# A change to a kernel

A Trainium2 kernel in Tile. Each change is traced through the code before it is run; then its result is given, and at the end why.

## The inputs

From the reference program:

~~~python
D_MODEL = 2048
BATCH = 1
SEQ = 256
DEPTH = 2
CONV_DIM = D_MODEL // 2
CONV_WIDTH = 31
NSA_HEADS = 16
NSA_HEAD_DIM = 64
NSA_KV_HEADS = 4
NSA_GROUP = NSA_HEADS // NSA_KV_HEADS
N_BRANCH = 3
CMP_LEN = 32
CMP_STRIDE = 16
CMP_HIDDEN = 2 * NSA_HEAD_DIM
SEL_LEN = 64
SEL_TOPK = 16
WINDOW = 512
Q_BLOCK = 128
FORCE_BONUS = 1e3
NEG_INF = -1e30
POOL_WINDOWS = (2, 4, 8, 16)
POOL_GROUPS = len(POOL_WINDOWS)
POOL_DIM = D_MODEL // POOL_GROUPS
D_FF = 4 * D_MODEL
EPS = 1e-6
Q_COLS = NSA_HEADS * NSA_HEAD_DIM
KV_COLS = NSA_KV_HEADS * NSA_HEAD_DIM
GATE_COLS = NSA_HEADS * N_BRANCH
IN_COLS = 2 * CONV_DIM + Q_COLS + 2 * N_BRANCH * KV_COLS + GATE_COLS
N_EVEN = (DEPTH + 1) // 2
N_ODD = DEPTH // 2
kernel_name = "hybrid_conv_nsa_pool_block"
_drawn_inputs = setup_inputs
def setup_inputs(seed: int = 0) -> dict:
    key = jax.random.key(seed)
    ks = jax.random.split(key, 24)
    nrm = lambda k, shape, s: jax.random.normal(k, shape, jnp.float32) * s
    dh = NSA_HEAD_DIM
    return {
        "x": nrm(ks[0], (BATCH, SEQ, D_MODEL), 1.0),
        "mix_norm": 1.0 + nrm(ks[1], (DEPTH, D_MODEL), 0.02),
        "mlp_norm": 1.0 + nrm(ks[2], (DEPTH, D_MODEL), 0.02),
        "w_mlp_in": nrm(ks[3], (DEPTH, D_MODEL, D_FF), D_MODEL ** -0.5),
        "w_mlp_out": nrm(ks[4], (DEPTH, D_FF, D_MODEL), D_FF ** -0.5),
        "w_in": nrm(ks[5], (N_EVEN, D_MODEL, IN_COLS), D_MODEL ** -0.5),
        "w_out": nrm(ks[6], (N_EVEN, D_MODEL, D_MODEL), D_MODEL ** -0.5),
        "conv_w": nrm(ks[7], (N_EVEN, CONV_WIDTH, CONV_DIM), CONV_WIDTH ** -0.5),
        "conv_b": nrm(ks[8], (N_EVEN, CONV_DIM), 0.01),
        "conv_ln_g": 1.0 + nrm(ks[9], (N_EVEN, CONV_DIM), 0.02),
        "conv_ln_b": nrm(ks[10], (N_EVEN, CONV_DIM), 0.01),
        "cmp_pos_k": nrm(ks[11], (N_EVEN, CMP_LEN, dh), 0.1),
        "cmp_pos_v": nrm(ks[12], (N_EVEN, CMP_LEN, dh), 0.1),
        "cmp_k_w1": nrm(ks[13], (N_EVEN, CMP_LEN * dh, CMP_HIDDEN), (CMP_LEN * dh) ** -0.5),
        "cmp_k_w2": nrm(ks[14], (N_EVEN, CMP_HIDDEN, dh), CMP_HIDDEN ** -0.5),
        "cmp_v_w1": nrm(ks[15], (N_EVEN, CMP_LEN * dh, CMP_HIDDEN), (CMP_LEN * dh) ** -0.5),
        "cmp_v_w2": nrm(ks[16], (N_EVEN, CMP_HIDDEN, dh), CMP_HIDDEN ** -0.5),
        "pool_w": nrm(ks[17], (N_ODD, POOL_GROUPS, POOL_DIM, POOL_DIM), POOL_DIM ** -0.5),
        "pool_scale": 1.0 + nrm(ks[18], (N_ODD, D_MODEL), 0.02),
        "final_norm": 1.0 + nrm(ks[19], (D_MODEL,), 0.02),
    }
def setup_inputs(seed=0):
    import zlib
    import numpy as np
    out = dict(_drawn_inputs(seed))
    spreads = {}
    factors = {'mix_norm': 3.814,
     'conv_b': 20.045,
     'conv_ln_g': 22.73,
     'conv_ln_b': 52.198,
     'cmp_pos_k': 8.0,
     'pool_scale': 17.466,
     'final_norm': 8.496,
     'mlp_norm': 7.187,
     'cmp_pos_v': 7.582}
    for name, (base, spread) in spreads.items():
        noise = np.random.default_rng([zlib.crc32(name.encode()), seed]).standard_normal(out[name].shape)
        drawn = base * np.exp(spread * noise) if base else spread * noise
        out[name] = __import__('jax').numpy.asarray(drawn.astype(out[name].dtype))
    for name, factor in factors.items():
        out[name] = (out[name] * factor).astype(out[name].dtype)
    return out
~~~

## The kernel

This version passes the check below. Parts that the changes do not touch are left out, as marked.

~~~python
from contextlib import ExitStack
import numpy as np
import concourse.bass as bass
import concourse.tile as tile
from concourse import mybir
from concourse._compat import with_exitstack
F32 = mybir.dt.float32
F32R = mybir.dt.float32r
AF = mybir.ActivationFunctionType
ALU = mybir.AluOpType
AX = mybir.AxisListType.X
PSUM = bass.MemoryType.PSUM
P = 128
S = 256
D = 2048
FF = 8192
KT = D // P
CONV = 1024
CW = 31
HEADS = 16
DH = 64
NCMP = 15
EPS = 1e-6
NEG = -1e30
AHEAD_DMA = 2
AHEAD_SPLIT = 2
RAW_BUFS = 3
PLAIN = 3
WARM = 4
RATE_GLU, RATE_KV, RATE_Q, RATE_O = 1.5, 1.3, 2.2, 1.5
W_BUFS = 3
O_ORDER = ((0, 0), (1, 0), (0, 1), (1, 1), (2, 0), (2, 1), (3, 0), (3, 1))
V_MIX0, V_MIX1, V_MLP0, V_MLP1, V_CB, V_LNG, V_LNB, V_PK, V_PV, V_PS, V_GF = 0, 16, 32, 48, 64, 72, 80, 88, 104, 120, 136
POOL_W = (2, 4, 8, 16)
class Weights:
    def __init__(self, tc, nc, pool, src, n):
        self.nc, self.pool, self.src, self.n = nc, pool, src, n
        self.raw, self.parts = {}, {}
        self.loaded = self.split = self.used = 0
        self.done, self.cut, self.lead, self.work = 0.0, 2, 0, self.pieces()
    def load(self, pieces=1):
        t = self.pool.tile([P, D], F32, tag="raw", bufs=RAW_BUFS, name="wraw")
        n = D // pieces
        for i in range(pieces):
            self.nc.sync.dma_start(t[:, i * n:(i + 1) * n], self.src[self.loaded, :, i * n:(i + 1) * n])
            yield
        self.raw[self.loaded] = t
        self.loaded += 1
    def load_to(self, k):
        while self.loaded <= min(k, self.n - 1):
            for _ in self.load():
                pass
    def pieces(self):
        nc = self.nc
        while self.split < self.n:
            if self.split >= PLAIN:
                raw = self.raw.pop(self.split)
                hi = self.pool.tile([P, D], F32R, tag="whi", bufs=W_BUFS, name="whi")
                lo = self.pool.tile([P, D], F32R, tag="wlo", bufs=W_BUFS, name="wlo")
# ... lines 60 to 73 left out
    def advance(self, k):
        while self.split < self.n and self.split + self.done < k:
            next(self.work)
    def quarter(self, q):
        self.advance(self.used + AHEAD_SPLIT - 1 + (q + 1) / 4)
    def next(self, k=4):
        u = self.used
        self.used += 1
        self.load_to(u + AHEAD_SPLIT + AHEAD_DMA)
        self.advance(u + AHEAD_SPLIT + self.lead)
        parts = (self.raw.pop(u),) if u < PLAIN else self.parts.pop(u)
        return [t.rearrange("p (k f) -> p k f", k=k) for t in parts]
@with_exitstack
def trunk(ctx: ExitStack, tc: tile.TileContext, a: dict, out: bass.AP, dump: dict | None = None):
# ... lines 88 to 90 left out
    const = ctx.enter_context(tc.tile_pool(name="const", bufs=1, side="left"))
    wpool = ctx.enter_context(tc.tile_pool(name="wpool", bufs=1, side="left"))
    act = ctx.enter_context(tc.tile_pool(name="act", bufs=1, side="left"))
    mm = nc.tensor.matmul
    W = Weights(tc, nc, wpool, a["ws"], a["ws"].shape[0])
    xraw = act.tile([P, KT, S], F32, tag="xr", bufs=1, name="xraw")
    vec = const.tile([P, a["vec"].shape[1]], F32, name="vec")
# ... lines 98 to 105 left out
    ident = const.tile([P, P], F32, name="ident")
    nc.scalar.dma_start(ident, a["ident"])
    identr = const.tile([P, P], F32R, name="identr")
    neg_half = const.tile([P, 2], F32, name="neg_half")
    nc.vector.memset(neg_half, -0.5)
    onesm = const.tile([P, P], F32, name="onesm")
    nc.vector.memset(onesm, 1.0 / CONV)
    def rms(ss, scale=1.0 / D):
        ms = const.tile([P, 2], F32, tag="ms", bufs=2, name="ms")
        nc.vector.tensor_scalar(ms, ss, scale, EPS, op0=ALU.mult, op1=ALU.add)
        r = const.tile([P, 2], F32, tag="r", bufs=2, name="r")
        nc.gpsimd.tensor_tensor(r, ms, neg_half, op=ALU.pow)
        return r
    def transpose(out, src):
        n = src.shape[0]
        nc.tensor.transpose(out, src, ident[0:n, 0:n])
    def split_evac(hi, lo, src):
        nc.scalar.activation(hi, src, AF.Copy)
        nc.vector.tensor_sub(lo, src, hi.bitcast(F32))
    xT = [None] * 4
    x = None
    def split_x_tile(dt, g0):
        if dt % 4 == 0:
            xT[dt // 4] = act.tile([P, 4, 512], F32R, tag="xT", bufs=4, name="xT")
        t, g = xT[dt // 4][:, dt % 4], vec[:, g0 + dt:g0 + dt + 1]
        nc.scalar.activation(t[:, 0:256], x[:, dt], AF.Copy, scale=g)
        nc.vector.scalar_tensor_tensor(t[:, 256:512], x[:, dt], g, t[:, 0:256].bitcast(F32),
                                       op0=ALU.mult, op1=ALU.subtract)
    with ExitStack() as mx:
        mix = mx.enter_context(tc.tile_pool(name="mix", bufs=1, side="right", reuse_waits="tile"))
        ps1 = mx.enter_context(ExitStack())
        ps = ps1.enter_context(tc.tile_pool(name="ps1", bufs=1, space=PSUM, reuse_waits="tile"))
        def acc1(n=256, dt=F32):
            return ps.tile([P, 512], dt, tag="acc", bufs=8, name="acc")[:, 0:n]
        zeros = mix.tile([P, 512], F32, tag="p", bufs=3, name="zeros")
# ... lines 141 to 143 left out
        def token_sum(src, out):
            for tok in range(2):
                mm(out[:, tok:tok + 1], src[:, tok * P:(tok + 1) * P], onesm[:, 0:1], start=(tok == 0), stop=True,
                   skip_group_check=True)
        def to_rows(src, t, out):
            for tok in range(2):
                transpose(t[:, tok * P:(tok + 1) * P], src[:, tok:tok + 1].to_broadcast([P, P]))
            nc.scalar.activation(out, t, AF.Copy)
        x32 = [mix.tile([P, 8, S], F32, tag="q8", bufs=2, name="x32") for _ in range(2)]
        sqt = mix.tile([P, 2, 4, S], F32, tag="e8", bufs=1, name="sq", padded_shape=[P, 2, 5, S])
# ... lines 154 to 165 left out
        r0 = const.tile([P, 2], F32, name="r0")
        rbc = mix.tile([P, S], F32, name="rbc")
        pss = acc1(2)
        def start_steps():
            yield lambda: token_sum(sq[0][:, 0], pss)
            yield lambda: nc.vector.tensor_copy(r0, rms(pss, CONV / D))
            yield lambda: None
            yield lambda: to_rows(r0, acc1(), rbc)
        for j in range(4):
            xT[j] = act.tile([P, 4, 512], F32R, tag="xT", bufs=4, name="xT")
            split_evac(xT[j][:, :, 0:256], xT[j][:, :, 256:512], x32[j // 2][:, 4 * (j % 2):4 * (j % 2) + 4])
        cw = const.tile([P, 8, CW], F32, name="cw")
# ... lines 178 to 181 left out
        def pump(n):
            nonlocal conv, credit
            credit = min(credit + n, 1000 if n > 100 else 24)
            while conv is not None and credit >= 1:
                what = next(conv, "end")
                if what == "end":
                    conv = None
                elif what == "wait":
                    return
                credit -= 1
        def beside(q):
            W.quarter(q)
            pump(rate)
            if steps:
                steps.pop(0)()
        def unit_cols(acc):
            w = W.next(16)
            for u in range(4):
                X = xT[u]
                for k in range(4):
                    kk_ = 4 * u + k
                    st, sp = kk_ == 0, kk_ == 15
                    if len(w) == 1:
                        mm(acc, w[0][:, kk_], x32[kk_ // 8][:, kk_ % 8], start=st, stop=sp)
                    else:
                        hi, lo = w
                        mm(acc, hi[:, kk_], X[:, k, 0:256], start=st, stop=False)
                        mm(acc, hi[:, kk_], X[:, k, 256:512], start=False, stop=False)
                        mm(acc, lo[:, kk_], X[:, k, 0:256], start=False, stop=sp)
                beside(u)
        def mm3_toks(acc, X, k, hi, lo, tok, first, last):
            xh, xl = X[:, k, tok * P:(tok + 1) * P], X[:, k, 256 + tok * P:256 + (tok + 1) * P]
            mm(acc, xh, hi, start=first, stop=False)
            mm(acc, xh, lo, start=False, stop=False)
            mm(acc, xl, hi, start=False, stop=last)
        ctile = act.tile([P, 8 * 286 + 8 * 256], F32, tag="xr", bufs=1, name="ctile")
# ... lines 218 to 221 left out
        csum = mix.tile([P, S], F32, name="csum")
# ... lines 223 to 243 left out
        def glu(ct, acc):
            sg = mix.tile([P, 256], F32, tag="row", bufs=4, name="sg")
            nc.vector.tensor_mul(sg, acc, rbc)
            nc.scalar.activation(sg, sg, AF.Sigmoid)
            nc.vector.tensor_mul(sg, sg, rbc)
            return sg
# ... lines 250 to 261 left out
        for i in range(2):
            t = mix.tile([P, KT, P], F32, tag="q8", bufs=2, name="w1")
            nc.gpsimd.dma_start(t, a["cmp_w1"][i])
            w1.append(t)
        w2 = const.tile([P, 2, P], F32, name="w2")
        nc.gpsimd.dma_start(w2, a["cmp_w2"])
        wgl = []
        for i in range(2):
            t = mix.tile([P, 512], F32, tag="tt", bufs=3, name="wgl")[:, 0:384]
            nc.gpsimd.dma_start(t, a["wgl"][:, i * 384:(i + 1) * 384])
            wgl.append(t.rearrange("p (k f) -> p k f", k=8))
        kk = mix.tile([P, 2, 5, 256], F32, tag="e8", bufs=1, name="kk")
        nc.gpsimd.memset(kk[:, :, 4], 0.0)
        for pr, v0 in enumerate((V_PK, V_PV)):
            nc.scalar.activation(kk[:, pr, 4, 0:32:2], vec[:, v0:v0 + 16], AF.Copy)
        def normed(acc, name):
            t = mix.tile([P, 256], F32, tag="row", bufs=4, name=name)
            nc.vector.tensor_mul(t, acc, rbc)
            return t
        for pr in range(2):
            for i in range(2):
# ... lines 283 to 285 left out
                for s in range(2):
                    src = t[64 * s:64 * s + 64]
                    nc.scalar.activation(kk[0:64, pr, 2 * i + s], src, AF.Copy)
                    nc.scalar.activation(kk[64:128, pr, 2 * i + s, 0:255], src[:, 1:256], AF.Copy)
        kk2 = mix.tile([P, 2, 2, 2, 256], F32R, name="kk2")
        klo = mix.tile([P, 2, 2, 256], F32R, name="klo")
        v = mix.tile([P, 2, 2, 256], F32, name="v")
        def keys_values(br):
            for i in range(2):
# ... lines 295 to 297 left out
                hi = mix.tile([P, 256], F32R, tag="row", bufs=4, name="khi")
                split_evac(hi, klo[:, i, br], t)
                for h in range(2):
                    for o in range(2):
                        nc.scalar.activation(kk2[64 * o:64 * o + 64, i, h, br], t[64 * h:64 * h + 64], AF.Copy)
            accs = [acc1() for _ in range(2)]
            for u in range(2):
                hi, lo = W.next(8)
                for tok in range(2):
                    for k in range(8):
                        mm3_toks(accs[tok], xT[2 * u + k // 4], k % 4, hi[:, k], lo[:, k], tok,
                                 u == 0 and k == 0, u == 1 and k == 7)
                        if k % 4 == 3:
                            beside(2 * tok + k // 4)
            for tok in range(2):
                nc.scalar.activation(v[:, br, tok], accs[tok], AF.Copy, scale=r0[:, tok:tok + 1])
        hid = mix.tile([P, 2, 4, 16], F32, name="hid")
        wg = [None]
        def hidden_steps(i):
            pc = []
            def product(k0):
                if k0 == 0:
                    pc.append(acc1(75))
                for k in range(k0, k0 + 4):
                    mm(pc[0], w1[i][:, k], kk[:, i, :, 2 * k:2 * k + 225:16], start=(k == 0), stop=(k == KT - 1))
            def silu():
                pb = const.tile([P, 1], F32, tag="pb", bufs=2, name="pb")
                nc.vector.tensor_copy(pb, pc[0][:, 60:61])
                hz = const.tile([P, 4, 15], F32, tag="hz", bufs=2, name="hz")
                nc.vector.tensor_scalar(hz.rearrange("p g n -> p (g n)"), pc[0][:, 0:60], pb, None, op0=ALU.add)
                hs = const.tile([P, 4, 15], F32, tag="hs", bufs=2, name="hs")
                nc.scalar.activation(hs, hz, AF.Sigmoid)
                nc.gpsimd.memset(hid[:, i, :, 15:16], 0.0)
                nc.vector.tensor_mul(hid[:, i, :, 0:15], hz, hs)
            return [lambda k0=k0: product(k0) for k0 in range(0, KT, 4)] + [silu]
        def split_gates():
            w = mix.tile([P, KT, P], F32R, tag="q8", bufs=2, name="wg")
            wg[0] = w
            for i in range(2):
                k = slice(8 * i, 8 * i + 8)
                nc.scalar.activation(w[:, k, 48:64], wgl[i][:, :, 0:16], AF.Copy, scale=0.0)
                split_evac(w[:, k, 0:48], w[:, k, 64:112], wgl[i])
        kcT = mix.tile([P, 2, 2, 2, 16], F32R, name="kcT")
        vb = mix.tile([P, 4, 4, 64], F32, name="vb")
        def cmp_keys():
            pc = acc1(64)
            mm(pc, w2[:, 0], hid[:, 0].rearrange("p g n -> p (g n)"), start=True, stop=True)
            kc = pc.rearrange("p (m h n) -> p m h n", m=2, h=2)
            nc.scalar.activation(kcT[:, :, :, 0], kc, AF.Copy)
            nc.scalar.activation(kcT[:, :, :, 1], kc, AF.Copy, scale=0.0)
            for half in range(2):
                b = slice(64 * half, 64 * half + 64)
                nc.vector.tensor_sub(kcT[b, :, half, 1], kc[b, :, half], kcT[b, :, half, 0].bitcast(F32))
        hv = mix.tile([P, 4, 4, 32], F32, tag="p", bufs=3, name="hv")
        nc.gpsimd.memset(hv, 0.0)
        nc.gpsimd.memset(vb, 0.0)
        def cmp_vals():
            for r in range(4):
                nc.scalar.activation(hv[:, :, r, 0:16], hid[:, 1], AF.Copy)
        def cmp_vals2():
            pc = acc1()
            for g in range(4):
                mm(pc[:, g * 64:(g + 1) * 64], hv[:, g].rearrange("p r n -> p (r n)"), w2[:, 1, 0:64],
                   start=True, stop=True)
            for r in range(4):
                nc.scalar.activation(vb[32 * r:32 * r + 32, :, r], pc[32 * r:32 * r + 32].rearrange(
                    "p (g d) -> p g d", g=4), AF.Copy)
        nop = lambda: None
        steps += [nop, nop] + hidden_steps(0) + hidden_steps(1) + [split_gates, cmp_keys,
                                                                   cmp_vals, nop, nop, cmp_vals2]
        keys_values(0)
        keys_values(1)
        assert not steps
        gates = mix.tile([P, 2, HEADS, 3], F32, name="gates")
# ... lines 372 to 376 left out
        gT = mix.tile([P, 256], F32, tag="row", bufs=4, name="gT")
        nc.scalar.activation(gT[0:112], pg, AF.Copy)
        pgt = [None]
        def gates_1():
            pgt = bank("T")[:, 0:224].rearrange("p (t c) -> p t c", t=2)
            for tok in range(2):
                transpose(pgt[:, tok], gT[0:112, tok * P:(tok + 1) * P])
            g = gates.rearrange("p t h b -> p t (h b)")
            nc.scalar.activation(g, pgt[:, :, 64:112], AF.Copy)
            nc.vector.tensor_add(g, g, pgt[:, :, 0:48])
            for tok in range(2):
                nc.scalar.activation(g[:, tok], g[:, tok], AF.Sigmoid, scale=r0[:, tok:tok + 1])
        masks = const.tile([P, P + 33], F32, name="masks")
        nc.gpsimd.dma_start(masks, a["masks"])
        cmaskr = const.tile([P, P], F32R, name="cmaskr")
        nc.scalar.activation(cmaskr, masks[:, 0:P], AF.Copy)
        valid = masks[:, P + 32:P + 33]
        madd = masks[:, P:P + 32].rearrange("p (t n) -> p t n", t=2)
        ps1.close()
        ps2 = mx.enter_context(ExitStack())
        ps = ps2.enter_context(tc.tile_pool(name="ps2", bufs=1, space=PSUM, reuse_waits="tile"))
        o_tok = mix.tile([P, 2, 1024], F32, tag="e8", bufs=1, name="o_tok")
        qT, Pt, Tt, SM, PV, PC, PP = {}, {}, {}, {}, {}, {}, {}
        def bank(tag, dt=F32):
            return ps.tile([P, 512], dt, tag=tag, bufs=2, name=tag)
        def of_step(s):
            return s // 4, s // 2 % 2, 1 - s % 2
        def scores(s):
            j, half, tok = of_step(s)
            n = P * (tok + 1)
            b = slice(64 * half, 64 * half + 64)
            S_ = bank("S")[:, 0:2 * n].rearrange("p (b k) -> p b k", b=2)
            q = qT[j][:, half, tok * P:(tok + 1) * P]
            mm(S_, q, kk2[:, j // 4, half, :, 0:n], start=True, stop=False)
            mm(S_, q[b], klo[b, j // 4, :, 0:n], start=False, stop=False)
            mm(S_[:, :, n - P:n], identr, cmaskr[:, None].to_broadcast([P, 2, P]), start=False, stop=True)
            if s % 4 == 0:
                SM[j] = const.tile([P, 2, 2, 2], F32, tag="sums", bufs=4, name="sums")
            nb = const.tile([P, 2], F32, tag="nb", bufs=3, name="nb")
            p = mix.tile([P, 2, n], F32, tag="p", bufs=3, name="p", padded_shape=[P, 2, 256])
            nc.vector.tensor_reduce(nb, S_, axis=AX, op=ALU.max, negate=True)
            nc.vector.tensor_scalar(nb, nb, r0[:, tok:tok + 1], None, op0=ALU.mult)
            for br in range(2):
                nc.scalar.activation(p[:, br], S_[:, br], AF.Exp, scale=r0[:, tok:tok + 1], bias=nb[:, br:br + 1],
                                     accum_out=SM[j][:, tok, half, br:br + 1])
            Pt[s] = p
        def transpose_p(s):
            tok = of_step(s)[2]
            n = 2 * (tok + 1)
            p = Pt.pop(s).rearrange("p b (k q) -> p (b k) q", q=P)
            tt = mix.tile([P, n, P], F32, tag="tt", bufs=3, name="tt", padded_shape=[P, 4, P])
            Tt[s] = tt
            t = bank("T")
            for i in range(n):
                transpose(t[:, i * P:(i + 1) * P], p[:, i])
            nc.scalar.activation(tt.rearrange("p b q -> p (b q)"), t[:, 0:n * P], AF.Copy)
        def values(s):
            j, half, tok = of_step(s)
            g = 2 * (j // 4) + half
            if s % 4 == 0:
                PV[j] = bank("PV").rearrange("p (t h b d) -> p t h b d", t=2, h=2, b=2)
            tt = Tt.pop(s)
            nk = tok + 1
            for br in range(2):
                for kb in range(nk):
                    mm(PV[j][:, tok, half, br], tt[:, br * nk + kb], v[:, br, kb, g * 64:(g + 1) * 64],
                       start=(s % 4 == 0 and br == 0 and kb == 0), stop=(kb == nk - 1), skip_group_check=True)
        def o_view(m, r):
            return o_tok[:, :, m * 512:(m + 1) * 512].rearrange("p t (h r d) -> p t h r d", h=2, r=4)[:, :, :, r]
        def combine(j):
            m, r = divmod(j, 4)
            w = const.tile([P, 2, 2, 2], F32, tag="w", bufs=2, name="w")
            nc.vector.reciprocal(w, SM.pop(j))
            nc.vector.tensor_mul(w, w, gates[:, :, 8 * m + r:8 * m + r + 5:4, 1:3])
            tmp = mix.tile([P, 2, 2, 2, 64], F32, tag="ln", bufs=3, name="cmb")
            nc.vector.tensor_tensor(tmp.rearrange("p t h b d -> p (t h b) d"),
                                    PV.pop(j).rearrange("p t h b d -> p (t h b) d"),
                                    w.rearrange("p t h b -> p (t h b)")[:, :, None].to_broadcast([P, 8, 64]),
                                    op=ALU.mult)
            nc.vector.tensor_add(o_view(m, r), tmp[:, :, :, 0], tmp[:, :, :, 1])
        def step(s):
            def run():
                if 0 <= s - 2 < 32:
                    transpose_p(s - 2)
                if s < 32:
                    scores(s)
                if 0 <= s - 3 < 32:
                    values(s - 3)
                if s >= 7 and s % 4 == 3:
                    combine((s - 7) // 4)
            return run
        def cmp_scores(j):
            m, r = divmod(j, 4)
            sc = bank("T")[:, 0:128].rearrange("p (t h i n) -> p t h i n", t=2, h=2, i=2)
            for tok in range(2):
                for half in range(2):
                    mm(sc[:, tok, half], qT[j][:, half, tok * P:(tok + 1) * P], kcT[:, m, half],
                       start=(tok == 0 and half == 0), stop=True, skip_group_check=True)
            if r == 0:
                PC[m] = mix.tile([P, 2, 2, 4, 16], F32, tag="scm", bufs=1, name="scm")
            lo = const.tile([P, 2, 2, 16], F32, tag="sclo", bufs=2, name="sclo")
            nc.scalar.activation(lo, sc[:, :, :, 1], AF.Copy)
            pc = PC[m][:, :, :, r]
            nc.vector.tensor_add(pc, sc[:, :, :, 0], lo)
            for tok in range(2):
                nc.vector.scalar_tensor_tensor(pc[:, tok], pc[:, tok], r0[:, tok:tok + 1],
                                               madd[:, tok, None].to_broadcast([P, 2, 16]),
                                               op0=ALU.mult, op1=ALU.add)
        def cmp_exp(m):
            PP[m] = mix.tile([P, 2, 2, 4, 32], F32, tag="pp", bufs=1, name="pp")
            nc.gpsimd.memset(PP[m], 0.0)
            cm = const.tile([P, 16], F32, tag="cm", bufs=2, name="cm")
            s3 = PC[m].rearrange("p t h r n -> p (t h r) n")
            nc.vector.tensor_reduce(cm, s3, axis=AX, op=ALU.max)
            nc.vector.tensor_tensor(s3, s3, cm[:, :, None].to_broadcast([P, 16, 16]), op=ALU.subtract)
            nc.scalar.activation(s3, s3, AF.Exp)
        def cmp_weigh(m):
            s3 = PC[m].rearrange("p t h r n -> p (t h r) n")
            sm = const.tile([P, 2, 2, 4], F32, tag="csm", bufs=2, name="csm")
            sm3 = sm.rearrange("p t h r -> p (t h r)")
            nc.vector.tensor_reduce(sm3, s3, axis=AX, op=ALU.add)
            nc.vector.reciprocal(sm3, sm3)
            for half in range(2):
                g = 2 * m + half
                nc.vector.tensor_mul(sm[:, :, half], sm[:, :, half], gates[:, :, 4 * g:4 * g + 4, 0])
            nc.vector.tensor_scalar(sm[:, 0], sm[:, 0], valid, None, op0=ALU.mult)
            pp = PP[m]
            nc.vector.tensor_tensor(pp.rearrange("p t h r n -> p (t h r) n")[:, :, 0:16], s3,
                                    sm3[:, :, None].to_broadcast([P, 16, 16]), op=ALU.mult)
            PC[m] = pp
        def cmp_transpose(m):
            t = bank("T")
            for tok in range(2):
                for half in range(2):
                    i = 2 * tok + half
                    transpose(t[:, i * P:(i + 1) * P], PC[m][:, tok, half].rearrange("p r n -> p (r n)"))
            pcT = mix.tile([P, 2, 2, P], F32, tag="ln", bufs=3, name="pcT")
            nc.scalar.activation(pcT.rearrange("p t g q -> p (t g q)"), t, AF.Copy)
            PC[m] = pcT
        def cmp_values(m):
            for half in range(2):
                g = 2 * m + half
                pv = bank("T")
                for tok in range(2):
                    mm(pv[:, tok * 256:(tok + 1) * 256], PC[m][:, tok, half], vb[:, g].rearrange("p r d -> p (r d)"),
                       start=(tok == 0), stop=True, skip_group_check=True)
                o = o_tok[:, :, g * 256:(g + 1) * 256]
                nc.vector.tensor_add(o, o, pv.rearrange("p (t d) -> p t d", t=2))
        yc = [None, None]
        ln = {}
        def ln_mean():
            pm = bank("T")[:, 0:256]
            mm(pm, onesm, csum, start=True, stop=True)
            ln["mean"] = mix.tile([P, 256], F32, tag="row", bufs=4, name="mean")
            nc.scalar.activation(ln["mean"], pm, AF.Copy)
        def ln_center(i):
            c = cacc[:, 2 * i:2 * i + 2]
            nc.vector.tensor_tensor(c, c, ln["mean"][:, None].to_broadcast([P, 2, 256]), op=ALU.subtract)
            ln[i] = mix.tile([P, 2, 256], F32, tag="ln", bufs=3, name="sq")
            nc.scalar.activation(ln[i], c, AF.Square)
        def ln_squares(i):
            sq = ln.pop(i)
            if i == 0:
                nc.vector.tensor_add(csum, sq[:, 0], sq[:, 1])
            else:
                for k in range(2):
                    nc.vector.tensor_add(csum, csum, sq[:, k])
        def ln_var():
            pv = bank("T")[:, 0:2]
            token_sum(csum, pv)
            ln["rstd"] = rms(pv, 1.0)
        def ln_rows():
            out = mix.tile([P, 256], F32, tag="row", bufs=4, name="rstd")
            to_rows(ln["rstd"], bank("T")[:, 0:256], out)
            ln["rstd"] = out
        def ln_scale(i):
            for ct in (2 * i, 2 * i + 1):
                nc.vector.scalar_tensor_tensor(cacc[:, ct], cacc[:, ct], vec[:, V_LNG + ct:V_LNG + ct + 1],
                                               ln["rstd"], op0=ALU.mult, op1=ALU.mult)
        def ln_swish(i):
            if i % 2 == 0:
                yc[i // 2] = mix.tile([P, 4, 512], F32R, tag="q8", bufs=2, name="yc")
            y = yc[i // 2]
            sg = mix.tile([P, 2, 256], F32, tag="ln", bufs=3, name="lsg")
            for k in range(2):
                ct = 2 * i + k
                nc.scalar.activation(sg[:, k], cacc[:, ct], AF.Sigmoid, bias=vec[:, V_LNB + ct:V_LNB + ct + 1])
                nc.vector.scalar_tensor_tensor(cacc[:, ct], cacc[:, ct], vec[:, V_LNB + ct:V_LNB + ct + 1],
                                               sg[:, k], op0=ALU.add, op1=ALU.mult)
            c = slice(2 * (i % 2), 2 * (i % 2) + 2)
            split_evac(y[:, c, 0:256], y[:, c, 256:512], cacc[:, 2 * i:2 * i + 2])
        both = lambda *fns: lambda: [f() for f in fns]
        one = lambda f, *a_: lambda: f(*a_)
        ln_steps = [ln_mean, nop] + [both(one(ln_center, i), one(ln_center, i + 1)) for i in (0, 2)]
        ln_steps += [both(one(ln_squares, i), one(ln_squares, i + 1)) for i in (0, 2)] + [ln_var, nop, ln_rows]
        ln_steps += [both(one(ln_scale, i), one(ln_swish, i)) for i in range(4)]
        yo = []
        def o_transposed(m, b):
            if not yo:
                yo.extend(act.tile([P, 4, 512], F32R, tag="xT", bufs=4, name="yo") for _ in range(2))
            tp = bank("T")
            for d2 in range(2):
                dt = 4 * m + 2 * b + d2
                for tok in range(2):
                    transpose(tp[:, d2 * 256 + tok * P:d2 * 256 + (tok + 1) * P], o_tok[:, tok, dt * P:(dt + 1) * P])
            split_evac(yo[m][:, 2 * b:2 * b + 2, 0:256], yo[m][:, 2 * b:2 * b + 2, 256:512],
                       tp.rearrange("p (d t) -> p d t", d=2))
        rate = RATE_Q
        steps += [gates_1]
        for j in range(8):
            if j == 7:
                steps[2] = both(steps[2], one(o_transposed, 0, 0))
                steps[3] = both(steps[3], one(o_transposed, 0, 1))
            qT[j] = mix.tile([P, 2, 256], F32R, tag="q", bufs=2, name="q")
            acc = bank("acc")[:, 0:256]
            unit_cols(acc)
            for h in range(2):
                b = slice(64 * h, 64 * h + 64)
                nc.scalar.activation(qT[j][b, h], acc[b], AF.Copy, scale=DH ** -0.5)
            for h in range(2):
                b, o = slice(64 * h, 64 * h + 64), slice(64 - 64 * h, 128 - 64 * h)
                nc.vector.scalar_tensor_tensor(qT[j][o, h], acc[b], DH ** -0.5, qT[j][b, h].bitcast(F32),
                                               op0=ALU.mult, op1=ALU.subtract)
            new = [step(4 * j + i) for i in range(4)]
            new[1] = both(new[1], one(cmp_scores, j))
            if j == 7:
                new += [step(s) for s in range(32, 36)]
            m = j // 4
            if j % 4 == 3:
                new[1] = both(new[1], one(cmp_exp, m))
                new[2] = both(new[2], one(cmp_weigh, m))
            if j == 4 or j == 7:
                new[-3] = both(new[-3], one(cmp_transpose, (j - 1) // 4))
                new[-1] = both(new[-1], one(cmp_values, (j - 1) // 4))
            if j == 0:
                new.insert(0, nop)
            steps += new
        rate = RATE_O
        xt = [None] * 4
        def load_x(i, n, tag, bufs):
            t = (act if tag == "xT" else mix).tile([P, n, S], F32, tag=tag, bufs=bufs, name="xt",
                                                   padded_shape=[P, 8, S])
            nc.sync.dma_start(t, a["xT"][:, 4 * i:4 * i + n])
            for q in range(n // 4):
                xt[i + q] = t[:, 4 * q:4 * q + 4]
        load_x(0, 8, "xT", 4)
        load_x(2, 4, "xT", 4)
        def o_half():
            if steps:
                steps.pop(0)()
            elif ln_steps and conv is None:
                ln_steps.pop(0)()
            pump(rate)
        accs = {}
        for dc, u in O_ORDER:
            if (dc, u) == (1, 0):
                while len(steps) > 4:
                    steps.pop(0)()
            if u == 0:
                accs[dc] = [bank("S" if dc == 1 else "acc").rearrange("p (f t) -> p f t", f=2) for _ in range(2)]
            if u == 1 and dc == 0:
                while steps:
                    steps.pop(0)()
                o_transposed(1, 0)
                o_transposed(1, 1)
                load_x(3, 4, "e8", 1)
            hi, lo = W.next()
            for k in range(4):
                X = yo[u][:, k]
                for ft in range(4):
                    acc = accs[dc][ft // 2][:, ft % 2]
                    f = slice(ft * P, (ft + 1) * P)
                    mm(acc, hi[:, k, f], X[:, 0:256], start=(u == 0 and k == 0 and ft % 2 == 0), stop=False,
                       skip_group_check=True)
                    mm(acc, hi[:, k, f], X[:, 256:512], start=False, stop=False, skip_group_check=True)
                    mm(acc, lo[:, k, f], X[:, 0:256], start=False, stop=(u == 1 and k == 3), skip_group_check=True)
                W.quarter(k)
                o_half()
            if u == 1:
                for i in range(2):
                    d = xt[dc][:, 2 * i:2 * i + 2]
                    nc.vector.tensor_add(d, d, accs[dc][i])
            if dc == 1 and u == 1:
                pump(1000)
                conv = None
        while ln_steps:
            ln_steps.pop(0)()
        if "cacc" in dump:
            nc.sync.dma_start(dump["cacc"], cacc)
# ... lines 666 to 668 left out
        ps = ctx.enter_context(tc.tile_pool(name="ps3", bufs=1, space=PSUM, reuse_waits="tile"))
        def bank3():
            return ps.tile([P, 512], F32, tag="acc", bufs=8, name="acc")
        x = act.tile([P, KT, S], F32, tag="xr", bufs=1, name="x")
        for i in range(8):
            hi, lo = W.next(8)
            acc = bank3().rearrange("p (f t) -> p f t", f=2)
            for k in range(8):
                X = yc[k // 4][:, k % 4]
                for ft in range(2):
                    f = slice(ft * P, (ft + 1) * P)
                    mm(acc[:, ft], hi[:, k, f], X[:, 0:256], start=(k == 0 and ft == 0), stop=False,
                       skip_group_check=True)
                    mm(acc[:, ft], hi[:, k, f], X[:, 256:512], start=False, stop=False, skip_group_check=True)
                    mm(acc[:, ft], lo[:, k, f], X[:, 0:256], start=False, stop=(k == 7), skip_group_check=True)
                if k % 2:
                    W.quarter(k // 2)
            nc.vector.tensor_add(x[:, 2 * i:2 * i + 2], xt[i // 2][:, 2 * (i % 2):2 * (i % 2) + 2], acc)
            for dt in (2 * i, 2 * i + 1):
                split_x_tile(dt, V_MLP0)
        if "x1" in dump:
            nc.sync.dma_start(dump["x1"], x)
    W.lead = 1
    mlp = ctx.enter_context(tc.tile_pool(name="mlp", bufs=1, side="right", reuse_waits="tile"))
    def add_squares(dt, ssq):
        if dt == 0:
            nc.scalar.activation(ssq, x[:, dt], AF.Square)
        else:
            j = mlp.tile([P, 256], F32, tag="sq", bufs=2, name="sq")
            nc.scalar.activation(j, x[:, dt], AF.Square)
            nc.vector.tensor_add(ssq, ssq, j)
    def ssq_tile():
        return mlp.tile([P, 256], F32, tag="ssq", bufs=2, name="ssq")
    def unit_wide(acc, X):
        hi, lo = W.next(16)
        for k in range(16):
            Xk = X[k // 4][:, k % 4]
            if k < 15:
                mm(acc, hi[:, k], Xk, start=(k == 0), stop=False)
            mm(acc[:, 0:256], lo[:, k], Xk[:, 0:256], start=False, stop=False)
        mm(acc, hi[:, 15], Xk, start=False, stop=True)
    def both_halves(acc):
        b = mlp.tile([P, 256], F32, tag="b", bufs=3, name="b")
        nc.scalar.activation(b, acc[:, 256:512], AF.Copy)
        t = mlp.tile([P, 256], F32, tag="t", bufs=3, name="t")
        nc.vector.tensor_add(t, acc[:, 0:256], b)
        return t
    def run_mlp(after):
        ssq = ssq_tile()
        r2 = mlp.tile([P, 256], F32, tag="r2", bufs=2, name="r2")
        for c in range(4):
            hT = []
            for ft in range(16):
                if ft % 4 == 0:
                    hT.append(mlp.tile([P, 4, 512], F32R, tag="h", bufs=5, name="h"))
                acc = bank3()
                unit_wide(acc, xT)
                t = both_halves(acc)
                nc.vector.scalar_tensor_tensor(t, t, 0.0, t, op0=ALU.max, op1=ALU.mult)
                h = hT[-1][:, ft % 4]
                split_evac(h[:, 0:256], h[:, 256:512], t)
                if c == 0 and 2 <= ft < 10:
                    add_squares(2 * ft - 4, ssq)
                    add_squares(2 * ft - 3, ssq)
                if c == 0 and ft == 12:
                    pr = bank3()[:, 0:256]
                    mm(pr, onesm, ssq, start=True, stop=True)
                    nc.vector.tensor_scalar(r2, pr, CONV / D, EPS, op0=ALU.mult, op1=ALU.add)
                    nc.vector.reciprocal(r2, r2)
            for dt in range(16):
# ... lines 739 to 745 left out
    def factor(ssq):
        pss = bank3()[:, 0:2]
        for tok in range(2):
            mm(pss[:, tok:tok + 1], ssq[:, tok * P:(tok + 1) * P], onesm[:, 0:1], start=(tok == 0), stop=True,
               skip_group_check=True)
        return rms(pss, CONV / D)
    pm = mlp.tile([P, 2, 4, 256], F32R, name="pm")
    for i in range(2):
        pmf = mlp.tile([P, 4, 256], F32, tag="z", bufs=4, name="pmf")
        nc.scalar.dma_start(pmf.rearrange("p g t -> p (g t)"), a["pm"][:, i * 1024:(i + 1) * 1024])
        nc.scalar.activation(pm[:, i], pmf, AF.Copy)
    first_cols = mlp.tile([P, 4, 15], F32, name="first_cols")
    nc.scalar.dma_start(first_cols.rearrange("p g t -> p (g t)"), a["first_cols"].to_broadcast([P, 60]))
    psw = mlp.tile([P, KT], F32, name="psw")
    for gi in range(4):
        nc.vector.tensor_scalar(psw[:, 4 * gi:4 * gi + 4], vec[:, V_PS + 4 * gi:V_PS + 4 * gi + 4],
                                1.0 / POOL_W[gi], None, op0=ALU.mult)
    ssq1 = ssq_tile()
    def after0(dt):
        split_x_tile(dt, V_MIX1)
        add_squares(dt, ssq1)
# ... lines 767 to 770 left out
    def pool_project(gi):
        hi, lo = W.next()
        acc = [bank3() for _ in range(2)]
        X = xT[gi]
# ... lines 775 to 782 left out
        z = [mlp.tile([P, 2, 512], F32R, tag="z", bufs=4, name="z") for _ in range(2)]
        for tok in range(2):
            r = r1[0][:, tok:tok + 1]
            nc.scalar.activation(z[tok][:, 0], acc[tok], AF.Copy, scale=r)
            nc.vector.scalar_tensor_tensor(z[tok][:, 1], acc[tok], r, z[tok][:, 0].bitcast(F32),
                                           op0=ALU.mult, op1=ALU.subtract)
        return z
    def pool_mean(gi, z):
        acc = [bank3().rearrange("p (f t) -> p f t", f=2) for _ in range(2)]
        for ft in range(4):
            o, f = acc[ft // 2][:, ft % 2], slice(ft * P, (ft + 1) * P)
            for i in range(2):
                mm(o, z[0][:, i, f], pm[:, 0, gi], start=(ft % 2 == 0 and i == 0), stop=False, skip_group_check=True)
                mm(o[:, P:256], z[1][:, i, f], pm[:, 1, gi, P:256], start=False, stop=(i == 1), skip_group_check=True)
        for i in range(2):
            o = acc[i][:, :, 0:15]
            nc.vector.tensor_tensor(o, o, first_cols[:, gi, None].to_broadcast([P, 2, 15]), op=ALU.mult)
        for ft in range(4):
            dt = 4 * gi + ft
            nc.vector.scalar_tensor_tensor(x[:, dt], acc[ft // 2][:, ft % 2], psw[:, dt:dt + 1], x[:, dt],
                                           op0=ALU.mult, op1=ALU.add)
            split_x_tile(dt, V_MLP1)
    z = {0: pool_project(0)}
    for gi in range(4):
        if gi < 3:
            z[gi + 1] = pool_project(gi + 1)
        pool_mean(gi, z.pop(gi))
    if "x3" in dump:
        nc.sync.dma_start(dump["x3"], x)
    ssq2 = ssq_tile()
    def last(dt):
        add_squares(dt, ssq2)
        nc.scalar.activation(x[:, dt], x[:, dt], AF.Copy, scale=vec[:, V_GF + dt:V_GF + dt + 1])
    run_mlp(last)
    r = factor(ssq2)
    row = bank3()[:, 0:256]
    for tok in range(2):
        transpose(row[:, tok * P:(tok + 1) * P], r[:, tok:tok + 1].to_broadcast([P, P]))
    rs = mlp.tile([P, 256], F32, tag="t", bufs=3, name="rs")
# ... lines 822 to 826 left out
def _units(w, k, f):
    K, F = w.shape
    u = w.reshape(K // (k * P), k, P, F // f, f).transpose(3, 0, 2, 1, 4)
    return u.reshape(-1, P, k * f)
# ... lines 831 to 843 left out
    def mlp(l):
        for c in range(4):
            fs = slice(c * 2048, (c + 1) * 2048)
            yield _units(n["w_mlp_in"][l][:, fs], 16, P)
            yield _units(n["w_mlp_out"][l][fs], 16, P)
# ... lines 849 to 859 left out
    madd = np.where(ok, 0.0, NEG).reshape(2, P, 16).transpose(1, 0, 2).reshape(P, 32)
# ... lines 861 to 878 left out
def kernel(**inputs):
    import concourse.bacc as bacc
    from concourse.bass_utils import run_bass_kernel_spmd
    arrays = _layout(inputs)
    nc = bacc.Bacc("TRN2", target_bir_lowering=False, num_devices=1)
    aps = {k: nc.dram_tensor(f"in_{k}", v.shape, mybir.dt.from_np(v.dtype), kind="ExternalInput").ap()
           for k, v in arrays.items()}
    out = nc.dram_tensor("out", (P, KT, S), F32, kind="ExternalOutput").ap()
    with tile.TileContext(nc) as tc:
        trunk(tc, aps, out)
    r = run_bass_kernel_spmd(nc, [{f"in_{k}": v for k, v in arrays.items()}], core_ids=[0])
    return r.results[0]["out"].transpose(2, 1, 0).reshape(1, S, D)
~~~

## The check

Each version is built for the chip and then run in the instruction-level simulator with its race detector on. The run must end, and the outputs must be finite and agree with the reference within bounds. A version can fail by a data race, a semaphore race, a deadlock, NaN or inf, wrong values, a read of memory that it has not written, or a refusal by the build. The simulator fills memory that was never written with NaN and refuses most reads of bytes that still belong to an earlier tile. Tile gives a tile its slot at its first write; tiles of one tag take their slots in the order in which the code first writes them, while other ready work may be reordered; a deadlock over slots is found when the kernel is built. The race detector takes semaphore waits and drains, with what follows from them, as order. Queue order serves between TensorE's matmuls and transposes, except in the row-tile case below; on another engine it does not order a compute instruction's write after an earlier compute instruction's read, whatever the distance. It also counts as data races, when nothing orders them, two engines on one PSUM bank and 32-partition quadrant, reads included; two matmuls from different row tiles of one tiling mode into one bank and quadrant; and two Pool instructions in which different Q7 cores both read or both write the same 16 partitions, the cores being counted from each operand's start partition. A wait on an engine's compute instruction covers its earlier compute instructions. Most reads of SBUF or PSUM bytes last written under another tensor's name are refused, padding included.

## Change 1, to the kernel above

~~~diff
--- before.py
+++ after.py
@@ -396,7 +396,7 @@
         ps2 = mx.enter_context(ExitStack())
         ps = ps2.enter_context(tc.tile_pool(name="ps2", bufs=1, space=PSUM, reuse_waits="tile"))
         o_tok = mix.tile([P, 2, 1024], F32, tag="e8", bufs=1, name="o_tok")
-        qT, Pt, Tt, SM, PV, PC, PP = {}, {}, {}, {}, {}, {}, {}
+        qT, Pt, Tt, SM, PV, PC, PP, ab = {}, {}, {}, {}, {}, {}, {}, {}
         def bank(tag, dt=F32):
             return ps.tile([P, 512], dt, tag=tag, bufs=2, name=tag)
         def of_step(s):
@@ -415,21 +415,27 @@
             nb = const.tile([P, 2], F32, tag="nb", bufs=3, name="nb")
             p = mix.tile([P, 2, n], F32, tag="p", bufs=3, name="p", padded_shape=[P, 2, 256])
             nc.vector.tensor_reduce(nb, S_, axis=AX, op=ALU.max, negate=True)
-            nc.vector.tensor_scalar(nb, nb, r0[:, tok:tok + 1], None, op0=ALU.mult)
-            for br in range(2):
-                nc.scalar.activation(p[:, br], S_[:, br], AF.Exp, scale=r0[:, tok:tok + 1], bias=nb[:, br:br + 1],
-                                     accum_out=SM[j][:, tok, half, br:br + 1])
-            Pt[s] = p
+            def exps():
+                for br in range(2):
+                    nc.scalar.activation(p[:, br], S_[:, br], AF.Exp, bias=nb[:, br:br + 1],
+                                         accum_out=SM[j][:, tok, half, br:br + 1])
+                return p
+            Pt[s] = exps
         def transpose_p(s):
-            tok = of_step(s)[2]
-            n = 2 * (tok + 1)
+            n = 2 * (of_step(s)[2] + 1)
             p = Pt.pop(s).rearrange("p b (k q) -> p (b k) q", q=P)
-            tt = mix.tile([P, n, P], F32, tag="tt", bufs=3, name="tt", padded_shape=[P, 4, P])
-            Tt[s] = tt
             t = bank("T")
             for i in range(n):
                 transpose(t[:, i * P:(i + 1) * P], p[:, i])
-            nc.scalar.activation(tt.rearrange("p b q -> p (b q)"), t[:, 0:n * P], AF.Copy)
+            def evac():
+                tt = mix.tile([P, n, P], F32, tag="tt", bufs=3, name="tt", padded_shape=[P, 4, P])
+                nc.scalar.activation(tt.rearrange("p b q -> p (b q)"), t[:, 0:n * P], AF.Copy)
+                return tt
+            Tt[s] = evac
+        def transposed():
+            for s in Tt:
+                if callable(Tt[s]):
+                    Tt[s] = Tt[s]()
         def values(s):
             j, half, tok = of_step(s)
             g = 2 * (j // 4) + half
@@ -456,18 +462,21 @@
             nc.vector.tensor_add(o_view(m, r), tmp[:, :, :, 0], tmp[:, :, :, 1])
         def step(s):
             def run():
+                transposed()
+                if 0 <= s - 1 < 32:
+                    Pt[s - 1] = Pt[s - 1]()
                 if 0 <= s - 2 < 32:
                     transpose_p(s - 2)
                 if s < 32:
                     scores(s)
-                if 0 <= s - 3 < 32:
-                    values(s - 3)
-                if s >= 7 and s % 4 == 3:
-                    combine((s - 7) // 4)
+                if 0 <= s - 4 < 32:
+                    values(s - 4)
+                if s >= 8 and s % 4 == 0:
+                    combine((s - 8) // 4)
             return run
         def cmp_scores(j):
             m, r = divmod(j, 4)
-            sc = bank("T")[:, 0:128].rearrange("p (t h i n) -> p t h i n", t=2, h=2, i=2)
+            sc = ab.pop(j)[:, 256:384].rearrange("p (t h i n) -> p t h i n", t=2, h=2, i=2)
             for tok in range(2):
                 for half in range(2):
                     mm(sc[:, tok, half], qT[j][:, half, tok * P:(tok + 1) * P], kcT[:, m, half],
@@ -478,10 +487,7 @@
             nc.scalar.activation(lo, sc[:, :, :, 1], AF.Copy)
             pc = PC[m][:, :, :, r]
             nc.vector.tensor_add(pc, sc[:, :, :, 0], lo)
-            for tok in range(2):
-                nc.vector.scalar_tensor_tensor(pc[:, tok], pc[:, tok], r0[:, tok:tok + 1],
-                                               madd[:, tok, None].to_broadcast([P, 2, 16]),
-                                               op0=ALU.mult, op1=ALU.add)
+            nc.vector.tensor_add(pc, pc, madd[:, :, None].to_broadcast([P, 2, 2, 16]))
         def cmp_exp(m):
             PP[m] = mix.tile([P, 2, 2, 4, 32], F32, tag="pp", bufs=1, name="pp")
             nc.gpsimd.memset(PP[m], 0.0)
@@ -505,6 +511,7 @@
                                     sm3[:, :, None].to_broadcast([P, 16, 16]), op=ALU.mult)
             PC[m] = pp
         def cmp_transpose(m):
+            transposed()
             t = bank("T")
             for tok in range(2):
                 for half in range(2):
@@ -514,6 +521,7 @@
             nc.scalar.activation(pcT.rearrange("p t g q -> p (t g q)"), t, AF.Copy)
             PC[m] = pcT
         def cmp_values(m):
+            transposed()
             for half in range(2):
                 g = 2 * m + half
                 pv = bank("T")
@@ -574,6 +582,7 @@
         def o_transposed(m, b):
             if not yo:
                 yo.extend(act.tile([P, 4, 512], F32R, tag="xT", bufs=4, name="yo") for _ in range(2))
+            transposed()
             tp = bank("T")
             for d2 in range(2):
                 dt = 4 * m + 2 * b + d2
@@ -582,25 +591,28 @@
             split_evac(yo[m][:, 2 * b:2 * b + 2, 0:256], yo[m][:, 2 * b:2 * b + 2, 256:512],
                        tp.rearrange("p (d t) -> p d t", d=2))
         rate = RATE_Q
+        W.cut = 4
         steps += [gates_1]
         for j in range(8):
             if j == 7:
                 steps[2] = both(steps[2], one(o_transposed, 0, 0))
                 steps[3] = both(steps[3], one(o_transposed, 0, 1))
             qT[j] = mix.tile([P, 2, 256], F32R, tag="q", bufs=2, name="q")
-            acc = bank("acc")[:, 0:256]
+            ab[j] = bank("acc")
+            acc = ab[j][:, 0:256]
             unit_cols(acc)
+            qf = mix.tile([P, 256], F32, tag="row", bufs=4, name="qf")
+            nc.vector.scalar_tensor_tensor(qf, acc, DH ** -0.5, rbc, op0=ALU.mult, op1=ALU.mult)
             for h in range(2):
                 b = slice(64 * h, 64 * h + 64)
-                nc.scalar.activation(qT[j][b, h], acc[b], AF.Copy, scale=DH ** -0.5)
+                nc.scalar.activation(qT[j][b, h], qf[b], AF.Copy)
             for h in range(2):
                 b, o = slice(64 * h, 64 * h + 64), slice(64 - 64 * h, 128 - 64 * h)
-                nc.vector.scalar_tensor_tensor(qT[j][o, h], acc[b], DH ** -0.5, qT[j][b, h].bitcast(F32),
-                                               op0=ALU.mult, op1=ALU.subtract)
+                nc.vector.tensor_sub(qT[j][o, h], qf[b], qT[j][b, h].bitcast(F32))
             new = [step(4 * j + i) for i in range(4)]
             new[1] = both(new[1], one(cmp_scores, j))
             if j == 7:
-                new += [step(s) for s in range(32, 36)]
+                new += [step(s) for s in range(32, 37)]
             m = j // 4
             if j % 4 == 3:
                 new[1] = both(new[1], one(cmp_exp, m))
@@ -688,7 +700,7 @@
                 split_x_tile(dt, V_MLP0)
         if "x1" in dump:
             nc.sync.dma_start(dump["x1"], x)
-    W.lead = 1
+    W.lead, W.cut = 1, 2
     mlp = ctx.enter_context(tc.tile_pool(name="mlp", bufs=1, side="right", reuse_waits="tile"))
     def add_squares(dt, ssq):
         if dt == 0:
~~~

### Trace

1. The hunks, in order.
 - A new dict `ab`.
 - `scores`: the multiply of `nb` by `r0` goes. The Exp pair becomes a closure `exps` in `Pt[s]`, touching tag "p", `SM` and the S bank.
 - `transpose_p`: the evacuation to tag "tt" becomes a closure `evac`, run by the new `transposed()`.
 - `step`: runs `transposed()` and the Exp of s-1, then `values(s - 4)` for `values(s - 3)`, and `combine((s - 8) // 4)` at s % 4 == 0 for `(s - 7) // 4` at s % 4 == 3.
 - `cmp_scores`: its PSUM moves from tag "T" to columns 256:384 of `ab[j]`, tag "acc". The `r0` scaling goes and `madd` is added by one `tensor_add`.
 - `cmp_transpose`, `cmp_values` and `o_transposed` call `transposed()` first.
 - Q loop: `W.cut = 4`, a new `qf` (tag "row"), `rbc` folded into q, and the tail steps become 32..36. `W.cut` goes back to 2 later.

2. Does the removed `r0` scaling return elsewhere? `nc.vector.scalar_tensor_tensor(qf, acc, DH ** -0.5, rbc, ...)` multiplies q by the row form of `r0`, filled by `to_rows(r0, acc1(), rbc)`. The scores then carry the factor, and `nb` is the negated maximum of those scores. Mask entries stay hugely negative. `qf` has one PSUM input and one SBUF input, which VectorE allows. Later reads of `qf` are SBUF reads, and `tensor_sub` has both inputs starting at the same partition, 64h. The scaling is consistent.

3. Do the deferred closures lose or overtake anything? Step 0: `scores(0)` leaves `Pt[0]` callable. Step 1: `Pt[0]()` writes p, then `scores(1)`. Step 2: `Pt[1]()`, `transpose_p(0)` leaves `Tt[0]` callable. Step 3: `transposed()` fills `Tt[0]`. Step 4: `values(0)` pops it. Middle, s=17: Exp of 16, transposes of 15, scores of 17, values of 13. Last, s=36: `values(32 - 0)` is index 32-0 for s-4=32, excluded by `< 32`; so the last values call is 31, at s=35. `transposed()` replaces values of existing keys only, so iterating over the dict is legal. Variables are bound per call. S holds two banks: bank s-1 is read by Exp in code before `scores(s+1)` needs its slot.

4. Slots of the other tags. `SM`: `SM[2]` is made at s=8 but first written by the Exp of 8 at s=9, after `combine(0)` at the end of s=8; two live of 4. `PV`: `PV[1]` is written at s=8 by `values(4)` before `combine(0)`; two live of 2, and `PV[2]` comes at s=12 after it. "T": a pending `evac` holds one bank, and the helpers that take a T bank late in a step call `transposed()` first, which frees it. These close.

5. Does the "acc" tag deadlock? The popped steps are needed. Unit 0 pops `gates_1`; then steps = nop, s0, s1+cmp0, s2, s3. Unit 1 pops the first four, leaving s3; five entries stand before each later unit. So `cmp_scores(j)` runs in unit j+1, when only `ab[j]` and `ab[j+1]` are live. For j=7 it runs in the output loop at k=2 of (0,0), whereas `accs[0][1]` is first written at k=0 and needs the slot of `ab[7]`. That write must wait for `cmp_scores(7)`, which comes later in the code. `cmp_scores(7)` needs `qT[7]`, `kcT`, `PC[1]` and a small `lo`, none of which depends on `accs[0]`. Other ready work may be reordered past the waiting matmul, so no cycle appears in the printed lines.

6. Does the start in `cmp_scores` harm the bank? The Trainium skill's PSUM page says `first_mm` clears bits over the whole bank and not data; the q accumulation in columns 0:256 is finished, and its data was already read into `qf`, on which `qT[j]` depends. No accumulation continues there.

7. At the O loop, are the S slots free for dc=1? Ten entries stand after unit 7: s27 to s36. (0,0) pops four, to s30. `while len(steps) > 4` pops s31 and s32, and step 32 runs the Exp of 31. All S readers are then traced before `accs[1]`. This closes.

8. Consumers of the shifted `combine`. `combine(j)` now sits at s = 8 + 4j: j=0 at 8, j=1 at 12, j=2 at 16, j=3 at 20, j=7 at 36. Formerly j=3 was at s=19. `combine(j)` is the plain writer of `o_tok`: `nc.vector.tensor_add(o_view(m, r), tmp[:, :, :, 0], tmp[:, :, :, 1])`. For j=3, m=0 and r=3, so it writes columns 192:256 and 448:512 for both tokens.

9. Who reads those columns first? `cmp_values(m)` does `nc.vector.tensor_add(o, o, pv...)` on `o_tok[:, :, g * 256:(g + 1) * 256]`, g=0 and 1 for m=0. It is attached by `if j == 4 or j == 7: ... new[-1] = both(new[-1], one(cmp_values, (j - 1) // 4))`. At j=4, `new` is s16, s17, s18, s19, so `new[-1]` is s19 followed by `cmp_values(0)`. Step 20, with `combine(3)`, is the first entry of j=5's list and is popped after it. Question: does another line write `o_tok` columns 192:256 before s19? No memset of `o_tok` stands between its creation and the step code; s8, s12 and s16 write only r=0, 1, 2 (columns 0:192 and 256:448).

10. What is in those bytes? `o_tok` takes tag "e8", bufs=1, the slot that `kk` had before. Column 192 of token 0 is byte 768 per partition; `kk`, 10240 bytes, was written there by `kk[0:64, pr, 2 * i + s]` at 0, 0, 192. So the first trip of `cmp_values(0)` (g=0) reads 64 columns per token that still belong to `kk`. Since the read precedes the write in the traced code, Tile orders `combine(3)` after it, so no schedule hides this. Later `combine(3)` would also overwrite the compressed-branch sum there.

11. Does m=1 suffer the same? At j=7 `new` runs to s36, `new[-1]` is s36, whose `combine(7)` precedes `cmp_values(1)`. It is in order; only the j=4 attachment lags by one step. `o_transposed(0, ·)` runs at s25 and s26, after s20, so it finds written bytes.

12. Weighing. The slot question on "acc" closes by reordering, and the contents of `pieces` under `W.cut = 4` are left out. The certain fault is the read of unwritten `o_tok` columns at s19, in program order on every schedule and ahead of the lost-sum value error that follows at s20. The forecast is a refused read of memory still holding another tile's data.

Verdict before the run: it reads memory that it has not written, or goes out of bounds (chance of passing: 4 in 100).

### Result

The version deadlocked.

~~~text
DeadlockException: Deadlock detected!
Tile acc_3300 (needed by I-3309, InstMatmult from kernel.py::661) is waiting for a slot of tag 'acc' (without tag= or offset=, a tile's tag is its name) of pool 'ps2' (bufs=2); all of that tag's slots are held by acc_3113, acc_3299.
Tile wraw_3504 (needed by I-3505, InstDMACopy from kernel.py::45) is waiting for a slot of tag 'raw' of pool 'wpool' (bufs=3); all of that tag's slots are held by wraw_2941, wraw_3114, wraw_3301.
If the tiles on a line above must be live at the same time, raise bufs= for their tag or give some of them another tag.
  line 899, in kernel: with tile.TileContext(nc) as tc:
~~~

## Trying a fix

Tag `acc` has 2 slots. Tile numbers follow the code: acc_3113 stands just before wraw_3114, so it is `ab[7]`; acc_3299 and acc_3300 are `accs[0][0]` and `accs[0][1]`. The change made `cmp_scores(7)` the last user of `ab[7]`, but attached to s29. After unit 7 the queue starts s27, s28, s29, so it is traced at k=2 of (0,0), behind the k=0 matmul I-3309 that needs its slot; step 5 of the trace wrongly counted on reordering. The stuck load wraw_3504 most likely follows from that. A repair can trace `cmp_scores(7)` before `accs[0]`: its inputs are ready once `qT[7]` is written. Earlier j release in time. The delay of `combine` by one step misplaces `cmp_values(0)` at s19, before `combine(3)` at s20 first writes its `o_tok` columns, as step 9 found; it moves behind s20.

~~~diff
--- before.py
+++ after.py
@@ -611,5 +611,8 @@
                 nc.vector.tensor_sub(qT[j][o, h], qf[b], qT[j][b, h].bitcast(F32))
             new = [step(4 * j + i) for i in range(4)]
-            new[1] = both(new[1], one(cmp_scores, j))
+            if j < 7:
+                new[1] = both(new[1], one(cmp_scores, j))
+            else:
+                cmp_scores(j)
             if j == 7:
                 new += [step(s) for s in range(32, 37)]
@@ -620,5 +623,8 @@
             if j == 4 or j == 7:
                 new[-3] = both(new[-3], one(cmp_transpose, (j - 1) // 4))
-                new[-1] = both(new[-1], one(cmp_values, (j - 1) // 4))
+            if j == 5:
+                new[0] = both(new[0], one(cmp_values, 0))
+            if j == 7:
+                new[-1] = both(new[-1], one(cmp_values, 1))
             if j == 0:
                 new.insert(0, nop)
~~~

`accs[0][0]` takes the slot of `ab[6]`, and `accs[0][1]` that of `ab[7]`, whose last readers now stand earlier in the code. `PC[1]` exists since j=4, and `cmp_exp(1)` still follows at s29. The queue length is unchanged. `pcT` of m=0 lives until s20 beside at most two `cmb` tiles in the three `ln` slots, and s25 still reads `o_tok` later. The main risk is left-out code: `pieces` under `W.cut = 4` and the conv steps' slots. Chance of passing: 83 in 100.

The patched version deadlocked.

~~~text
DeadlockException: Deadlock detected!
Tile sq_3837 (needed by I-3838, InstActivation from kernel.py::544) is waiting for a slot of tag 'ln' of pool 'mix' (bufs=3); all of that tag's slots are held by sq_3814, sq_3817, sq_3834.
Tile wraw_3917 (needed by I-3918, InstDMACopy from kernel.py::45) is waiting for a slot of tag 'raw' of pool 'wpool' (bufs=3); all of that tag's slots are held by wraw_3690, wraw_3763, wraw_3839.
If the tiles on a line above must be live at the same time, raise bufs= for their tag or give some of them another tag.
  line 905, in kernel: with tile.TileContext(nc) as tc:
~~~

### A second try, on top of the first

The first cause held: the `acc` wait is gone, and another fault shows behind it. Tag `ln` has 3 slots, but `ln_steps` traces `ln_center` 0 to 3 before the first `ln_squares`: sq_3814, sq_3817 and sq_3834 hold the slots, and sq_3837 of `ln_center(3)` waits in I-3838 for `ln_squares(0)`. The load wraw_3839 is numbered between them, so a unit starts there and `W.quarter(0)` precedes `ln_squares(0)`. A split piece likely writes `whi` on ScalarE, behind I-3838, and `wlo` on VectorE, ahead of `ln_squares(0)`; that closes the circle and keeps a `raw` slot from wraw_3917. `W.cut = 4` likely set this off, as the order of `ln_steps` is old. A repair can trace `ln_squares(0)` before `ln_center(3)`; mended there, the finer cut stays. The `lsg` tiles never exceed three.

~~~diff
--- before.py
+++ after.py
@@ -576,6 +576,7 @@
         both = lambda *fns: lambda: [f() for f in fns]
         one = lambda f, *a_: lambda: f(*a_)
-        ln_steps = [ln_mean, nop] + [both(one(ln_center, i), one(ln_center, i + 1)) for i in (0, 2)]
-        ln_steps += [both(one(ln_squares, i), one(ln_squares, i + 1)) for i in (0, 2)] + [ln_var, nop, ln_rows]
+        ln_steps = [ln_mean, nop, both(one(ln_center, 0), one(ln_center, 1)),
+                    both(one(ln_center, 2), one(ln_squares, 0), one(ln_center, 3))]
+        ln_steps += [one(ln_squares, 1), both(one(ln_squares, 2), one(ln_squares, 3)), ln_var, nop, ln_rows]
         ln_steps += [both(one(ln_scale, i), one(ln_swish, i)) for i in range(4)]
         yo = []
~~~

At most three `sq` tiles are now live in code order: 0, 1, 2, then 1, 2, 3. `ln_squares(0)` needs only the square of `ln_center(0)`, traced before it, and `csum`, whose earlier reader in `ln_mean` is traced two steps sooner. The sum keeps its order and the step count stays the same. What remains is a further wait or a wrong value in the left-out split code under `W.cut = 4`, and any fault these two deadlocks hid. Chance of passing: 79 in 100.

The patched version passed the check.

The run confirms that both slot deadlocks are gone; it was not run on a chip. The patch cures them and gives up the late place of `cmp_scores(7)`. The cause of the `ln` deadlock rests partly on left-out split code, and no run tested the `cmp_values(0)` hunk alone. The forecast's "two steps sooner" is false: `ln_mean` stands three entries ahead of the step that now holds `ln_squares(0)`.

## Why change 1 failed

The rule, from the build's message: a first write waits for a slot of its tag, and the build found no order that frees one. That TensorE work stays in code order here is inferred. Before the change, `cmp_scores` took its PSUM from `bank("T")`, so the q bank was free once `qT[j]` was made.

The first repair uncovered a second deadlock of the same kind. `ln_steps` named four squares tiles for three slots before it consumed one. That is harmless only while the consumer can pass the waiting producer. The old order passed the check before the change, so its safety hung on what else was queued between them. That the finer weight pieces under `W.cut = 4` closed the circle is likely, but `pieces` is left out and no run isolates it. Consuming tile 0 before tile 3 is first written removes the dependence on that.

On a chip. The build stops while the instructions are being ordered, so no program exists and nothing reaches a chip.

The trace in hindsight. Step 5 found the place and the exact order, then closed with "Other ready work may be reordered past the waiting matmul", turning a permission into a guarantee. The inversion should have stayed open as a deadlock found at build. Step 12 repeats the error, and ranks a read found in the simulator ahead of a build failure.

Step 4 stopped short of tag "ln". Counting the tiles that `ln_steps` takes against its three slots would have shown a second place whose safety hung on what else was queued between producer and consumer, beside a changed `W.cut`.

Steps 8 to 10 recount correctly: `cmp_values(0)` on s19 comes before `combine(3)` on s20. By the printed code that is a further fault, but the build stopped before any read could show it. The patched version lacks it, as `one(cmp_values, 0)` follows s20.

To carry over. When a change lets a rotating tile be used by deferred work, compare its last use with the first write of the tile bufs places later in code order, above all where a loop ends and the next takes two tiles of that tag. Recount the old places that hold more tiles than slots as well. Do not count on the scheduler reordering its way out.
